# A change to a kernel

A Trainium2 kernel in raw Bass. Each change is traced through the code before it is run; then its result is given, and at the end why.

## The inputs

From the reference program:

~~~python
D_MODEL = 1024
BATCH = 1
SEQ = 512
DEPTH = 2
GRID_W = 64
CTX_LEN = 256
D_MIX = D_MODEL
GROUP_W = D_MIX // 4
HEAD_DIM = 64
NA_HEADS = GROUP_W // HEAD_DIM
NA_WIN_ROWS = 8
NA_WIN_COLS = 16
CONV_CH = GROUP_W
CONV_K = 31
GQA_Q_HEADS = GROUP_W // HEAD_DIM
GQA_KV_HEADS = GQA_Q_HEADS // 2
DIFF_HEADS = 4
DIFF_QK_DIM = GROUP_W // (2 * DIFF_HEADS)
DIFF_V_DIM = 2 * DIFF_QK_DIM
N_EXPERTS = 16
D_EXPERT = D_MODEL
EC_CAPACITY_FACTOR = 2
Q_BLOCK = 128
ROPE_BASE = 10000.0
EPS = 1e-6
IN_SPLITS = (
    NA_HEADS * HEAD_DIM, NA_HEADS * HEAD_DIM, NA_HEADS * HEAD_DIM,
    2 * CONV_CH,
    GQA_Q_HEADS * HEAD_DIM, GQA_KV_HEADS * HEAD_DIM, GQA_KV_HEADS * HEAD_DIM,
    2 * DIFF_HEADS * DIFF_QK_DIM, 2 * DIFF_HEADS * DIFF_QK_DIM, DIFF_HEADS * DIFF_V_DIM,
)
D_IN = sum(IN_SPLITS)
IN_OFFSETS = tuple(int(v) for v in np.cumsum(IN_SPLITS)[:-1])
kernel_name = "hybrid_parallel_group_diffusion_block"
~~~

The reference program's inputs, by name, type and shape:

~~~text
x: float32 [1, 512, 1024]
c: float32 [1, 1024]
ctx: float32 [1, 256, 1024]
c_ctx: float32 [1024]
norm1_g: float32 [2, 1024]
w_mod: float32 [2, 1024, 6144]
b_mod: float32 [2, 6144]
w_in: float32 [2, 1024, 2560]
na_rpb: float32 [2, 4, 15, 31]
conv_dw_w: float32 [2, 31, 256]
conv_dw_b: float32 [2, 256]
conv_ln_g: float32 [2, 256]
conv_ln_b: float32 [2, 256]
conv_pw_w: float32 [2, 256, 256]
conv_pw_b: float32 [2, 256]
gqa_qn_g: float32 [2, 64]
gqa_kn_g: float32 [2, 64]
diff_lq1: float32 [2, 32]
diff_lk1: float32 [2, 32]
diff_lq2: float32 [2, 32]
diff_lk2: float32 [2, 32]
diff_norm_g: float32 [2, 64]
w_out: float32 [2, 1024, 1024]
norm2_g: float32 [2, 1024]
w_router: float32 [2, 1024, 16]
w_gate: float32 [2, 16, 1024, 1024]
w_up: float32 [2, 16, 1024, 1024]
w_down: float32 [2, 16, 1024, 1024]
final_g: float32 [1024]
~~~

## The kernel

This version passes the check below. Parts that the changes do not touch are left out, as marked.

~~~python
from contextlib import ExitStack
import math
import numpy as np
import concourse.bass as bass
from concourse import mybir
F32 = mybir.dt.float32
ALU = mybir.AluOpType
ACT = mybir.ActivationFunctionType
AX = mybir.AxisListType
P = 128
D = 1024
KD = D // P
LAT, CTX = 512, 256
TOK = LAT + CTX
TL, TC = LAT // P, CTX // P
LAYERS = 2
# ... lines 17 to 25 left out
RING = 4
BLK = 512
MOD_BLOCKS = 6 * D // BLK
# ... lines 29 to 62 left out
EX_AT = BT_AT + 4 * BIAS_DR * GRID_W
PT_AT = EX_AT + 3 * TOK
# ... lines 65 to 87 left out
def program(nc, a, out):
    ctx = ExitStack()
    with ctx:
        def sb(name, shape):
            return ctx.enter_context(nc.sbuf_tensor(name, shape, F32))
# ... lines 93 to 100 left out
        cond_w = sb("cond_w", [P, KD, 32])
        mod = sb("mod", [P, LAYERS, 48, 2])
# ... lines 103 to 110 left out
        ps = ctx.enter_context(nc.psum_tensor("ps", [P, 8, 512], F32))
        route = nc.dram_tensor("route", [E, 2, TOK], F32, kind="Internal").ap()
        def view(at, *shape, parts=P):
            n = int(np.prod(shape))
            v = arena[0:parts, at:at + n]
            if len(shape) == 2:
                v = v.rearrange("p (a b) -> p a b", b=shape[1])
            if len(shape) == 3:
                v = v.rearrange("p (a b c) -> p a b c", b=shape[1], c=shape[2])
            return v
# ... lines 121 to 123 left out
        def cst(name, parts=P):
            lo, hi = CONST[name]
            return const[0:parts, lo:hi]
# ... lines 127 to 129 left out
        qk = view(QK_AT, 11, TOK)
        val = view(V_AT, 6, 640)
        acc, th, z = view(ACC_AT, 2, ACCW), view(TH_AT, 2, TOK), view(Z_AT, 2, ZW)
        a_raw = arena[:, ACC_AT:ACC_AT + 2 * TOK].rearrange("p (a b) -> p a b", b=TOK)
        tab = view(TAB_AT, 4, LAT)
        tmp = [view(TA_AT, TOK), view(TB_AT, TOK), view(TH_AT, TOK)]
        conv_y = view(Z_AT, 2, TOK)
        hn_tmp = [tmp[0], tmp[1], view(ACC_AT, TOK)]
        rope_tmp = [view(ACC_AT + TOK + i * LAT, LAT) for i in range(2)]
        bt = view(BT_AT, 4, BIAS_DR * GRID_W)
        ex = view(EX_AT, 3, TOK)
        pt = view(PT_AT, TOK)
        qst = view(QST_AT, 16, P)
        pw = view(PW_AT, 2, 256)
        otok = view(OT_AT, TOK)
        utok = view(UTOK_AT, 6, D)
        gl, gc = view(GL_AT, TL, P), view(GC_AT, TC, 64)
        s_lat, s_ctx = view(SL_AT, LAT), view(SC_AT, CTX)
        yl, yc = view(YL_AT, D), view(YC_AT, D)
        pbl, pbc = view(PBL_AT, 2, LAT), view(PBC_AT, 2, CTX)
# ... lines 150 to 155 stand in the diff
        cum, pos = view(CUM_AT, TOK, parts=E), view(POS_AT, TOK, parts=E)
        he = [view(HE_AT + i * KD * 64, KD, 64) for i in range(3)]
        h_tok = [view(HTOK_AT + i * 512, 512) for i in range(3)]
        filled = [ctx.enter_context(nc.semaphore(f"filled{s}")) for s in range(RING)]
        used = [ctx.enter_context(nc.semaphore(f"used{s}")) for s in range(RING)]
        names = ("loaded x_loaded stored cond_tanh cond_done mod_mm mod_cp mod_pk mod_ev self0 gain_done lam_dot lam_exp fin_mm fin_sq "
                 "fin_root fin_rinv fin_out").split()
        sig = {n: ctx.enter_context(nc.semaphore(n)) for n in names}
# ... lines 164 to 181 left out
        def attn_since(l, kind):
            done = (0, 0) if (l, kind) == (0, "lat") else (TL, 0) if kind == "ctx" else (TL, TC)
# ... lines 184 to 186 left out
                sig[n, l] = ctx.enter_context(nc.semaphore(f"{n}_{l}"))
        def parts_of(l, second=False):
# ... lines 189 to 199 stand in the diff
            for key in STREAMS[l]:
                at[key] = n_at
                n_at += 1
            at["exp", l] = n_at
# ... lines 204 to 209 left out
        def values(i):
            return [("v", i, t) for t in range(TL + TC)]
        v = values(0)
        P_STEPS = [("blk", 0), v[0], v[1], ("mod", 4), v[2], ("pick", 4), v[3], ("mod", 5), v[4], ("pick", 5), v[5],
                   ("t", 4), ("t", 5)]
        P_STEPS += [("blk", 1), ("t", 6), ("mod", 6), ("t", 7), ("pick", 6), ("mod", 7), ("pick", 7), ("t", 8), ("t", 9)]
        P_STEPS += [("blk", 2)] + [("t", i) for i in (0, 1, 2, 3)]
        P_STEPS += [("blk", 3), ("t", 10), ("c_mean",)] + values(1)[:3] + [("c_sq",)] + values(1)[3:5] + [("c_var",)]
# ... lines 218 to 225 stand in the diff
        def t_width(l, kind):
            return TOK if (l == 0 or kind == "k") else LAT
# ... lines 228 to 230 left out
        def kinds(l):
            return ("lat", "ctx") if l == 0 else ("lat",)
# ... lines 233 to 250 left out
        def _(sp):
# ... lines 252 to 254 left out
            def fill(n, src):
                s = n % RING
                if n >= RING:
                    sp.wait_ge(used[s], n // RING)
                sp.dma_start(ring[:, s, :, :], src).then_inc(filled[s], 16)
            sp.dma_start(h[:], a["x"]).then_inc(sig["x_loaded"], 16)
            for l in range(LAYERS):
                for key in STREAMS[l]:
                    if key[0] == "mod":
                        fill(at[key], a["w_mod"][key[1] // MOD_BLOCKS, key[1] % MOD_BLOCKS])
                    elif key[0] == "in":
                        fill(at[key], a["w_in"][l, IN_ORDER[key[2]]])
                    else:
                        fill(at[key], a["w_out"][l, key[2]])
                with sp.Fori(0, PAIRS) as p:
                    for j in range(12):
                        n = at["exp", l] + j
                        s = n % RING
                        sp.wait_ge(used[s], p * 3 + n // RING)
                        sp.dma_start(ring[:, s, :, :], a["w_exp"][l, p, j]).then_inc(filled[s], 16)
            for k in range(KD):
                sp.wait_ge(sig["fin_out"], k + 1)
                sp.dma_start(out[:, k, :], u[:, k, 0:LAT]).then_inc(sig["stored"], 16)
# ... lines 278 to 287 stand in the diff
                    n, sem, count = held
                    pe.wait_ge(sem, count)
                    pe.sem_inc(used[n % RING], 1)
            owed = []
# ... lines 292 to 323 stand in the diff
                    for t0, n, c in parts:
                        mm = pe.matmul(ps[:, c, 0:n], cst("ones_d"), ex[:, k % 2, t0:t0 + n],
# ... lines 326 to 328 left out
            for l in range(LAYERS):
                norm_sum("n1", l, parts_of(l))
                if l == 0:
                    pe.wait_ge(sig["cond_done"], 1)
                    modulation(range(4))
# ... lines 334 to 338 left out
                for step in P_STEPS:
                    what = step[0]
                    if what == "blk":
                        blk = step[1]
                        if now:
                            owed.append(now)
                        w = ready(at["in", l, blk])
                        if blk == 0:
                            pe.wait_ge(sig["n1_root", l], since("n1_root", l) + 1)
                    elif what == "t":
                        kind, _, ct, _ = T_TILES[step[1]]
# ... lines 350 to 352 left out
                        halves = [(0, LAT, b)] + ([(LAT, CTX, b + 1)] if t_width(l, kind) > LAT else [])
# ... lines 354 to 359 left out
                        pay()
                        now = (at["in", l, blk], sig["t_mm", l], since("t_mm", l) + nt)
                    elif what == "v":
                        _, c0, cn, _ = V_COLS[step[1]]
                        t = step[2]
# ... lines 365 to 371 left out
                        mm.then_inc(sig["v_mm", l], 1)
                        nv += 1
# ... lines 374 to 382 stand in the diff
                            for t0, n, c in pc:
                                s0 = t0 + (2 * HALO if c else 0)
                                mm = pe.matmul(ps[:, 6 + c, 0:n], cst("ones_c"), acc[:, j, s0:s0 + n],
                                               start=j == 0, stop=j == 1)
                        mm.then_inc(sig["c_mean", l], 1)
                    elif what == "c_var":
                        pe.wait_ge(sig["c_sq", l], since("c_sq", l) + 2)
                        for j in range(2):
                            for t0, n, c in pc:
                                mm = pe.matmul(ps[:, 6 + c, 0:n], cst("ones_c"), tmp[j][:, t0:t0 + n],
                                               start=j == 0, stop=j == 1)
                        mm.then_inc(sig["c_var", l], 1)
                    elif what == "c_pw":
                        co = step[1]
# ... lines 397 to 407 left out
                    elif what == "hn":
                        pe.wait_ge(sig["t_ev", l], since("t_ev", l) + len(T_TILES))
                        pe.wait_ge(sig["c_out", l], since("c_out", l) + 2)
                        for i, (tile, g) in enumerate(HN):
                            pe.wait_ge(sig["hn_sq", l], since("hn_sq", l) + i + 1)
                            wd = t_width(l, g)
                            for t0, n, c in parts_of(0)[:1 if wd == LAT else 2]:
                                mm = pe.matmul(ps[:, (0, 2, 6)[i] + c, 0:n], cst("ones_h"), hn_tmp[i][:, t0:t0 + n],
# ... lines 416 to 435 left out
                if l == 0:
                    pe.wait_ge(sig["mod_ev"], MOD_BLOCKS)
                for kind in kinds(l):
                    s, s0 = at_sem, attn_since(l, kind)
                    lat = kind == "lat"
# ... lines 441 to 443 left out
                    def outputs_transposed(it):
                        pe.wait_ge(s["o_ev"], s0["o_ev"] + it * 12 + 12)
# ... lines 446 to 450 left out
                    def tile(it, first):
                        def scores(j):
                            if j in GROUPS:
                                pe.wait_ge(s["q_st"], it * 10 + (s0["q_st"] + STAGED[GROUPS.index(j)]))
# ... lines 455 to 460 left out
                        if not first:
                            outputs_transposed(it - 1)
                        for i in range(12):
                            if i in DIFF:
                                pe.wait_ge(s["p_diff"], it * 4 + (s0["p_diff"] + i - 3))
                            else:
                                pe.wait_ge(s["s_exp"], it * 16 + (s0["s_exp"] + last_score[i] + 1))
                            src = ex[:, last_score[i] % AHEAD, :]
                            if i:
                                pe.wait_ge(s["t_dve"], it * 12 + (s0["t_dve"] + i))
                                if lat:
                                    pe.wait_ge(s["t_act"], it * 12 + (s0["t_act"] + i))
                            elif not first:
                                pe.wait_ge(s["y_ev"], it * 2 + s0["y_ev"])
                            for x, kt in enumerate(ktiles):
                                if i and x == 4:
                                    pe.wait_ge(s["o_ev"], it * 12 + (s0["o_ev"] + i))
                                mm = pe.transpose(ps[:, 6 + x // 4, P * (x % 4):P * (x % 4) + P],
                                                  src[:, P * x:P * x + P], cst("ident"))
# ... lines 480 to 484 left out
                            pe.wait_ge(s["t_dve"], it * 12 + (s0["t_dve"] + i + 1))
                            if lat:
                                pe.wait_ge(s["t_act"], it * 12 + (s0["t_act"] + i + 1))
                            if i and not lat:
                                pe.wait_ge(s["o_ev"], it * 12 + (s0["o_ev"] + i))
                            v0 = v_col[i] - (HD if i % 2 else 0)
                            for x, kt in enumerate(ktiles):
                                mm = pe.matmul(ps[:, 7, 0:P], pt[:, P * x:P * x + P], val[:, kt, v0:v0 + P],
                                               start=x == 0, stop=x == len(ktiles) - 1)
# ... lines 494 to 499 stand in the diff
                    outputs_transposed(trips - 1)
                    pe.wait_ge(s["y_ev"], s0["y_ev"] + 2 * trips)
                wp = parts_of(0)[:2 - l]
                for i in range(2):
                    pe.wait_ge(sig["dn_sq", l], since("dn_sq", l) + i + 1)
                    for t0, n, c in wp:
                        mm = pe.matmul(ps[:, 2 * i + c, 0:n], cst("ones_h"), ex[:, i, t0:t0 + n], start=True, stop=True)
                    mm.then_inc(sig["dn_mm", l], 1)
                pe.wait_ge(sig["dn_done", l], since("dn_done", l) + 2)
# ... lines 509 to 518 stand in the diff
                        w = ready(at["out", l, blk])
                    if i >= 2:
                        pe.wait_ge(sig["o_ev", l], since("o_ev", l) + i - 1)
# ... lines 522 to 526 left out
                    pay()
                    if ct == 3:
                        owed.append((at["out", l, blk], sig["o_mm", l], since("o_mm", l) + i + 1))
                    if i >= 2:
                        norm_sum("n2", l, wp, [i - 2])
                pay()
                norm_sum("n2", l, wp, [KD - 2, KD - 1])
                nt = TL + (TC if l == 0 else 0)
# ... lines 535 to 543 left out
                for x in range(2):
                    mm = pe.transpose(ps[:, 3, P * x:P * x + 16 * nt], rt[0:16 * nt, P * x:P * x + P],
                                      cst("ident", 16 * nt)[:, 0:16 * nt])
                mm.then_inc(sig["r_mm", l], 1)
                pe.wait_ge(sig["o_ev", l], since("o_ev", l) + 8)
                for x in range(2 * nt):
                    if x >= 2:
                        pe.wait_ge(sig["ut_ev", l], since("ut_ev", l) + x - 1)
                    for y in range(4):
                        mm = pe.transpose(ps[:, 4 + x % 2, P * y:P * y + P],
                                          u[:, 4 * (x % 2) + y, P * (x // 2):P * (x // 2) + P], cst("ident"))
                    mm.then_inc(sig["ut_mm", l], 1)
                pe.wait_ge(sig["r_aff", l], since("r_aff", l) + 1)
# ... lines 557 to 564 stand in the diff
                mm.then_inc(sig["r_ptr", l], 1)
                both = l == 0
                XW = 192 if both else P
                pe.wait_ge(sig["ut_ev", l], since("ut_ev", l) + 2 * nt)
                pe.wait_ge(sig["mod_ev"], 2 * MOD_BLOCKS)
                xe = [view(XE_AT + i * KD * 192, KD, XW) for i in range(2)]
                def gather(buf, cnt, dts=range(KD)):
                    pe.wait_ge(sig["e_g", l], cnt * 1 + 1)
                    for dt in dts:
# ... lines 574 to 581 left out
                        if both:
                            for t in range(TC):
                                mm = pe.matmul(ps[:, b, 64:128], utok[:, TL + t, P * dt:P * dt + P], gc[:, t, :],
                                               start=t == 0, stop=t == TC - 1)
# ... lines 586 to 588 left out
                def block_products(i, bank, cols, stationary, w):
                    for k in range(KD):
                        for c in range(2):
                            if i < 2:
                                mm = pe.matmul(ps[64 * c:64 * c + 64, bank, cols:cols + 256], stationary(k, i),
                                               w[i][:, k, 256 * c:256 * c + 256], start=k == 0, stop=k == KD - 1)
                                continue
                            for e in range(2):
                                g = 32 * (2 * c + e)
                                mm = pe.matmul(ps[g:g + 32, bank, cols:cols + 256], stationary(k, 2 + e),
# ... lines 599 to 606 left out
                with pe.Fori(0, PAIRS // 2) as pp:
                    for half_p in range(2):
                        buf = half_p
                        pe.wait_ge(sig["e_xev", l], pp * 16 + (half_p + 1) * 8)
                        n0 = at["exp", l] + 12 * half_p
                        held = []
                        ht0 = pp * (2 * NI) + (l * 3 * PAIRS + NI * half_p)
# ... lines 614 to 618 left out
                        def transpose_h(i):
                            pe.wait_ge(sig["e_h", l], pp * (2 * NI) + NI * half_p + i + 1)
                            for q in range(4):
                                mm = pe.transpose(ps[:, 2 * i, P * q:P * q + P], h_tok[i][:, P * q:P * q + P], cst("ident"))
                            mm.then_inc(sig["e_ht"], 1)
                        for x in range(4):
                            half, gu = x // 2, x % 2
# ... lines 626 to 632 stand in the diff
                                    held = [(n, sig["e_gu", l], pp * 16 + 8 * half_p + 2 * x + e + 1)]
                            if x == 3:
                                transpose_h(0)
                            if both:
                                if x == 0:
                                    pe.wait_ge(sig["e_acc", l], pp * 16 + half_p * 8)
                                mm = block_products(2, 4 + gu, 256 * half, tokens, w)
                                mm.then_inc(sig["e_cgu"], 1)
                                held = [(n0 + 2 * x + e, sig["e_cgu"], pp * 8 + 4 * half_p + x + 1) for e in range(2)]
                        dn = 0
                        for dh in range(2):
                            w = []
# ... lines 645 to 651 stand in the diff
                                dn += 1
                                count = pp * (2 * DN) + DN * half_p + dn
                                if i == 2:
                                    held = [(n0 + 8 + 2 * dh + e, sig["e_dn", l], count) for e in range(2)]
                                elif not both:
                                    held = [(n, sig["e_dn", l], count)]
                                if dn == 1:
                                    for ii in range(1, NI):
                                        transpose_h(ii)
                                    pe.wait_ge(sig["e_acc", l], (pp * 2 + half_p) * 8)
                                    gather(1 - buf, pp * 2 + half_p + 1, range(4))
                        gather(1 - buf, pp * 2 + half_p + 1, range(4, KD))
                        while held:
                            release(held.pop(0))
                        pe.wait_ge(sig["e_s", l], pp * 2 + half_p + 1)
                        pe.wait_ge(sig["e_y", l], pp * (2 * DN) + DN * half_p + DN)
                        pe.wait_ge(sig["e_xev", l], (pp * 2 + half_p + 2) * 8)
                        for dt in range(KD):
                            pe.wait_ge(sig["e_acc", l], pp * 16 + half_p * 8 + max(dt - 1, 0))
                            if both and half_p:
                                pe.matmul(ps[:, 4 + dt % 2, 0:CTX], yc[:, P * dt:P * dt + P], s_ctx, start=True, stop=True)
                            pe.matmul(ps[:, 6 + dt % 2, :], yl[:, P * dt:P * dt + P], s_lat, start=True,
                                      stop=True).then_inc(sig["e_sc", l], 1)
            for k in range(KD):
                pe.wait_ge(sig["fin_sq"], k + 1)
                pe.matmul(ps[:, 0, :], cst("ones_d"), ex[:, k % 2, 0:LAT], start=k == 0,
                          stop=k == KD - 1).then_inc(sig["fin_mm"], 1)
        @block.scalar
        def _(act):
            act.wait_ge(sig["loaded"], 48)
            act.activation(cond_t[:], cond[:], ACT.Tanh, scale=0.5).then_inc(sig["cond_tanh"], 1)
            def norm(which, l, parts):
# ... lines 684 to 693 left out
                act.activation(ex[:, 2, 0:t1], bank2(0, t1), ACT.Sqrt, bias=cst("eps")).then_inc(sig[which + "_root", l], 1)
# ... lines 695 to 701 left out
            for l in range(LAYERS):
# ... lines 703 to 711 left out
                for step in P_STEPS:
# ... lines 713 to 740 left out
                    elif what == "c_var":
                        act.wait_ge(sig["c_var", l], since("c_var", l) + 1)
                        act.activation(tmp[2][:, 0:wc], bank2(6, wc), ACT.Sqrt,
                                       bias=cst("eps")).then_inc(sig["c_root", l], 1)
# ... lines 745 to 760 left out
                    elif what == "hn":
                        for i, (tile, g) in enumerate(HN):
                            wd = t_width(l, g)
                            act.wait_ge(sig["hn_mm", l], since("hn_mm", l) + i + 1)
                            act.activation(hn_tmp[i][:, 0:wd], bank2((0, 2, 6)[i], wd), ACT.Sqrt,
                                           bias=cst("eps")).then_inc(sig["hn_root", l], 1)
                act.wait_ge(sig["v_mm", l], since("v_mm", l) + nv)
                act.activation(u[:, 2:4, 0:wc], conv_y[:, :, 0:wc], ACT.Copy).then_inc(sig["c_y", l], 1)
                for kind in kinds(l):
                    s, s0 = at_sem, attn_since(l, kind)
                    lat = kind == "lat"
                    k0, kn, trips = (0, TOK, TL) if lat else (LAT, CTX, TC)
                    def outputs(it):
                        base = it * P + k0
                        act.wait_ge(s["y_mm"], it * 2 + (s0["y_mm"] + 1))
                        act.activation(u[:, 4:8, bass.ds(base, P)], ps[:, 6, :].rearrange("p (a b) -> p a b", b=P),
                                       ACT.Copy).then_inc(s["y_ev"], 1)
                        act.wait_ge(s["y_mm"], it * 2 + (s0["y_mm"] + 2))
                        act.activation(u[:, 0:2, bass.ds(base, P)], ps[:, 7, 0:CTX].rearrange("p (a b) -> p a b", b=P),
                                       ACT.Copy).then_inc(s["y_ev"], 1)
                    def tile(it, first):
                        def exp(j):
                            act.wait_ge(s["s_max"], it * 16 + (s0["s_max"] + j + 1))
# ... lines 784 to 791 left out
                        for i in range(12):
                            if lat:
                                act.wait_ge(s["t_mm"], it * 24 + (s0["t_mm"] + 2 * i + 2))
                                act.activation(pt[:, LAT:TOK], ps[:, 7, 0:CTX], ACT.Copy).then_inc(s["t_act"], 1)
# ... lines 796 to 805 left out
                for i in range(2):
                    act.wait_ge(sig["dn_mm", l], since("dn_mm", l) + i + 1)
                    act.activation(ex[:, i, 0:wc], bank2(2 * i, wc), ACT.Sqrt, bias=cst("eps")).then_inc(sig["dn_root", l], 1)
# ... lines 809 to 830 left out
                with act.Fori(0, PAIRS // 2) as pp:
                    for half_p in range(2):
                        def tanh(i):
                            if i < 2:
                                act.wait_ge(sig["e_gu", l], pp * 16 + 8 * half_p + 5 + i)
                            else:
                                act.wait_ge(sig["e_cgu"], pp * 8 + 4 * half_p + 3)
                            act.activation(h_tok[i], ps[:, 2 * i, :], ACT.Tanh, scale=0.5).then_inc(sig["e_tanh", l], 1)
                        def h_transposed(i):
                            act.wait_ge(sig["e_ht"], pp * (2 * NI) + (l * 3 * PAIRS + NI * half_p + i + 1))
# ... lines 841 to 845 left out
                        def take_y(dh, i):
                            act.wait_ge(sig["e_dn", l], pp * (2 * DN) + DN * half_p + (DN // 2) * dh + i + 1)
                            act.wait_ge(sig["e_sc", l], pp * 16 + 8 * half_p)
# ... lines 849 to 868 left out
                        take_gather(1 - half_p, pp * 2 + half_p + 1, range(4, KD))
# ... lines 870 to 875 left out
            act.activation(ex[:, 2, 0:LAT], ps[:, 0, :], ACT.Sqrt, bias=cst("eps")).then_inc(sig["fin_root"], 1)
        @block.vector
        def _(dve):
# ... lines 879 to 893 left out
            dve.tensor_copy(cond_w[:, :, :].rearrange("p k (r c) -> p k r c", c=2),
                            cond[:].unsqueeze(2).to_broadcast([P, KD, 16, 2])).then_inc(sig["cond_done"], 1)
            dve.wait_ge(sig["lam_exp"], 1)
            for l in range(LAYERS):
                link(dve.tensor_tensor(lam[:, 2 * l:2 * l + 1], lam[:, 2 * l + 1:2 * l + 2], lam[:, 2 * l:2 * l + 1],
# ... lines 899 to 918 stand in the diff
                                         ALU.mult).then_inc(sig["gain_done"], 1)
                dve.wait_ge(sig["gain_done"], 2 * l + i + 1)
# ... lines 921 to 930 left out
            for l in range(LAYERS):
                me = ("self", l)
                if l == 0:
                    modulation(range(4))
                    dve.wait_ge(sig["mod_ev"], 4)
# ... lines 936 to 940 left out
                link(dve.tensor_scalar(qn_s[:, 1:2], sm(l, "dn"), 1.0 - LAM_INIT[l], None, ALU.mult), me)
                if l == 0:
# ... lines 943 to 951 stand in the diff
                    dve.wait_ge(sig["t_ev", l], since("t_ev", l) + place("t", 6 + j) + 1)
                    for t0, n, c in pc:
# ... lines 954 to 963 left out
                with dve.Fori(1, TAPS) as i:
                    for j in range(2):
                        dve.wait_ge(sig["tap", l], i * 2 + j - 1)
                        dve.scalar_tensor_tensor(acc[:, j, 0:n], z[:, j, bass.ds(i, n)], taps[:, j, bass.ds(i, 1)],
# ... lines 968 to 1010 left out
                if l == 0:
                    modulation(range(8, MOD_BLOCKS))
                    dve.wait_ge(sig["mod_ev"], MOD_BLOCKS)
                    make_gain(0, 1)
                for kind in kinds(l):
                    s, s0 = at_sem, attn_since(l, kind)
                    lat = kind == "lat"
                    k0, kn, trips = (0, TOK, TL) if lat else (LAT, CTX, TC)
                    SELF = (4 if lat else 0) + 12 + 8
                    def tile(it):
                        cnt = [0]
                        def chain(ins):
                            cnt[0] += 1
                            ins.then_inc(s["self"], 1)
                            dve.wait_ge(s["self"], it * SELF + (s0["self"] + cnt[0]))
                        def top(j):
                            dve.wait_ge(s["s_mm"], it * 16 + (s0["s_mm"] + j + 1))
# ... lines 1028 to 1030 left out
                            if lat and j >= NA0:
# ... lines 1032 to 1034 left out
                                chain(dve.tensor_copy(ex[:, j % AHEAD, LAT:TOK], ps[:, b + 1, 0:CTX]))
# ... lines 1036 to 1039 left out
                        def difference(i):
                            j1 = last_score[i]
                            j0 = j1 - 1
                            dve.wait_ge(s["s_exp"], it * 16 + (s0["s_exp"] + j1 + 1))
# ... lines 1044 to 1051 left out
                        for i in range(12):
                            n = LAT if lat else CTX
                            dve.wait_ge(s["t_mm"], it * (24 if lat else 12) + (s0["t_mm"] + (2 if lat else 1) * i + 1))
# ... lines 1055 to 1059 left out
                            if i not in DIFF:
                                dve.wait_ge(s["s_exp"], it * 16 + (s0["s_exp"] + j + 1))
                                chain(dve.reciprocal(rsum[:, j:j + 1], sums[:, j:j + 1]))
                            dve.wait_ge(s["o_mm"], it * 12 + (s0["o_mm"] + i + 1))
                            o0 = HD * (i % 2)
                            dve.tensor_scalar(otok[:, HD * i:HD * i + HD], ps[:, 7, o0:o0 + HD], rsum[:, j:j + 1], None,
                                              ALU.mult).then_inc(s["o_ev"], 1)
                            if i + 1 in DIFF:
# ... lines 1068 to 1073 stand in the diff
                        tile(it)
                wc = TOK if l == 0 else LAT
                for i in range(2):
                    dve.wait_ge(sig["dn_root", l], since("dn_root", l) + i + 1)
                    link(dve.reciprocal(ex[:, i, 0:wc], ex[:, i, 0:wc]), me)
                    dve.scalar_tensor_tensor(u[:, 6 + i, 0:wc], u[:, 6 + i, 0:wc], qn_s[:, 1:2], ex[:, i, 0:wc], ALU.mult,
# ... lines 1080 to 1089 stand in the diff
                        last = dve.scalar_tensor_tensor(h[:, i, t0:t0 + n], ps[:, 4 + 2 * (i % 2) + c, 0:n],
                                                        mod[:, l, 16 + i, c:c + 1], h[:, i, t0:t0 + n], ALU.mult, ALU.add)
# ... lines 1092 to 1094 left out
                nt = TL + (TC if l == 0 else 0)
# ... lines 1096 to 1114 left out
                groups = [(0, LAT, CAP_L)] + ([(LAT, CTX, CAP_C)] if l == 0 else [])
# ... lines 1116 to 1121 left out
                    link(dve.tensor_tensor_scan(cum[:, t0:t0 + n], wrk[:, t0:t0 + n], wrk[:, t0:t0 + n], 0.0, ALU.add,
                                                ALU.max), me)
# ... lines 1124 to 1130 stand in the diff
                dve.wait_ge(sig["r_ptr", l], since("r_ptr", l) + 1)
                link(dve.tensor_copy(ptok[:, 0:nt, 0:E], ps[:, 3, 0:E * nt].rearrange("p (t e) -> p t e", e=E)), me)
                def one_hot(cnt, off):
                    dve.wait_ge(sig["e_xmm", l], cnt * 8)
                    last = dve.tensor_tensor(gl[:, :, :].rearrange("p t (e j) -> p t e j", j=64),
                                             cst("iota").unsqueeze(1).unsqueeze(1).to_broadcast([P, TL, 2, 64]),
                                             ptok[:, 0:TL, bass.ds(off, 2)].unsqueeze(3).to_broadcast([P, TL, 2, 64]),
                                             ALU.is_equal)
                    if both:
                        last = dve.tensor_tensor(gc[:, :, :].rearrange("p t (e j) -> p t e j", j=32),
                                                 cst("iota")[:, 0:32].unsqueeze(1).unsqueeze(1).to_broadcast([P, TC, 2, 32]),
                                                 ptok[:, TL:TL + TC, bass.ds(off, 2)].unsqueeze(3).to_broadcast([P, TC, 2, 32]),
# ... lines 1143 to 1146 left out
                with dve.Fori(0, PAIRS // 2) as pp:
                    for half_p in range(2):
                        dve.wait_ge(sig["e_bc", l], (pp * 2 + half_p + 1) * 16 * (4 if both else 2))
                        dve.wait_ge(sig["e_sc", l], (pp * 2 + half_p) * 8)
                        last = dve.scalar_tensor_tensor(s_lat, pbl[:, 0, :], cst("j_lat"), pbl[:, 1, :], ALU.is_equal, ALU.mult)
                        if both and half_p:
                            last = dve.scalar_tensor_tensor(s_ctx, pbc[:, 0, :], cst("j_ctx"), pbc[:, 1, :], ALU.is_equal,
                                                            ALU.mult)
                        last.then_inc(sig["e_s", l], 1)
                        one_hot(pp * 2 + half_p + 1, pp * 4 + (2 * half_p + 2))
                        for i in range(NI):
                            dve.wait_ge(sig["e_tanh", l], pp * (2 * NI) + NI * half_p + i + 1)
                            dve.scalar_tensor_tensor(h_tok[i], h_tok[i], 1.0, ps[:, 2 * i, :], ALU.add,
                                                     ALU.mult).then_inc(sig["tap", l], 1)
                            dve.wait_ge(sig["tap", l], pp * (2 * NI) + (2 * TAPS + NI * half_p + i + 1))
                            if i < 2:
                                dve.wait_ge(sig["e_gu", l], pp * 16 + 8 * half_p + 7 + i)
                            else:
                                dve.wait_ge(sig["e_cgu"], pp * 8 + 4 * half_p + 4)
                            dve.tensor_tensor(h_tok[i], h_tok[i], ps[:, 2 * i + 1, :], ALU.mult).then_inc(sig["e_h", l], 1)
                        for dt in range(KD):
                            dve.wait_ge(sig["e_sc", l], pp * 16 + 8 * half_p + dt + 1)
# ... lines 1169 to 1182 left out
        def _(pool):
            for l in range(LAYERS):
# ... lines 1185 to 1193 left out
                for kind in kinds(l):
# ... lines 1195 to 1198 left out
                    def stage(g, t0, before):
                        for x, (pn, src, dst, tiles, units) in enumerate(STAGE[g]):
                            pool.tensor_copy(qst[dst:dst + pn, units, :],
                                             qk[src:src + pn, tiles, bass.ds(t0, P)]).then_inc(s["q_st"], 1)
# ... lines 1203 to 1210 left out
                    with pool.Fori(1, trips) as it:
                        for g in range(3):
                            pool.wait_ge(s["s_mm"], it * 16 + (s0["s_mm"] - 16 + (4, 12, 16)[g]))
# ... lines 1214 to 1223 left out
                with pool.Fori(0, PAIRS // 2) as pp:
                    for half_p in range(2):
                        pool.wait_ge(sig["e_s", l], pp * 2 + half_p)
# ... lines 1227 to 1329 left out
~~~

## The check

Each version is built for the chip and then run in the instruction-level simulator with its race detector on. The run must end, and the outputs must be finite and agree with the reference within bounds. A version can fail by a data race, a semaphore race, a deadlock, NaN or inf, wrong values, a read of memory that it has not written, or a refusal by the build. The simulator fills memory that was never written with NaN and refuses most reads of bytes that still belong to an earlier tile.

## Change 1, to the kernel above

~~~diff
--- before.py
+++ after.py
@@ -150,6 +150,7 @@
         ptok = view(PTOK_AT, 6, E + 2)
         rt = view(CUM_AT, 256)
         MOD_TOK = {"": [view(EX_AT + i * 256, 256) for i in range(2)], "in": [view(TA_AT, 256), view(TB_AT, 256)],
+                   "context": [view(PT_AT + (1 + i) * CTX, CTX) for i in range(2)],
                    "out": [view(PT_AT + i * 256, 256) for i in range(2)]}
         lg = view(LG_AT, 6, E)
         afft, wrk = view(AFFT_AT, TOK, parts=E), view(WRK_AT, TOK, parts=E)
@@ -189,11 +190,12 @@
             both = [(0, LAT, 0), (LAT, CTX, 1)]
             return both[:1] if (l and second) else both
         IN_ORDER = (1, 2, 0, 3, 4)
+        MOD_C = MOD_BLOCKS
         STREAM = [("mod", m) for m in range(4)] + [("in", 0, 0)] + [("mod", m) for m in (4, 5)]
         STREAM += [("in", 0, 1)] + [("mod", m) for m in (6, 7)] + [("in", 0, b) for b in (2, 3, 4)]
         STREAM += [("mod", m) for m in range(8, MOD_BLOCKS)]
-        STREAM += [("out", 0, 0)] + [("mod", m) for m in (12, 13)] + [("out", 0, 1)]
-        STREAM += [("mod", m) for m in range(14, 2 * MOD_BLOCKS)]
+        STREAM += [("mod", MOD_C + m) for m in range(RING * TC)]
+        STREAM += [("out", 0, 0)] + [("mod", m) for m in (20, 21)] + [("out", 0, 1)] + [("mod", m) for m in (22, 23)]
         STREAMS = [STREAM, [("in", 1, b) for b in range(IN_BLOCKS)] + [("out", 1, b) for b in range(OUT_BLOCKS)]]
         at, n_at = {}, 0
         for l in range(LAYERS):
@@ -218,8 +220,8 @@
         P_STEPS += values(1)[5:] + [("t", 11), ("c_tanh",), ("t", 12), ("c_pw", 0)]
         P_STEPS += [("blk", 4), ("t", 13), ("c_pw", 1), ("hn_sq",), ("t", 14), values(2)[0], ("hn",)]
         P_STEPS += [x for i, v in enumerate(values(2)[1:]) for x in (v, ("rope", i))] + [("rope", 5), ("rope", 6)]
-        OUT_STEPS = [[("g", 0), ("mod", 12), ("g", 1), ("pick", 12), ("g", 2), ("mod", 13), ("g", 3), ("pick", 13), ("g", 4),
-                      ("mod", 14), ("g", 5), ("pick", 14), ("g", 6), ("mod", 15), ("g", 7), ("pick", 15)],
+        OUT_STEPS = [[("g", 0), ("mod", 20), ("g", 1), ("pick", 20), ("g", 2), ("mod", 21), ("g", 3), ("pick", 21), ("g", 4),
+                      ("mod", 22), ("g", 5), ("pick", 22), ("g", 6), ("mod", 23), ("g", 7), ("pick", 23)],
                      [("g", i) for i in range(KD)]]
         def place(kind, i):
             return max(n for n, x in enumerate([x for x in P_STEPS if x[0] == kind]) if x[1] == i)
@@ -278,10 +280,10 @@
             sp.wait_ge(sig["stored"], 16 * KD)
         @block.tensor
         def _(pe):
-            def ready(n, p3=None):
+            def ready(n, turn=None, fills=1):
                 s = n % RING
                 v = 16 * (n // RING + 1)
-                pe.wait_ge(filled[s], v if p3 is None else p3 * 48 + v)
+                pe.wait_ge(filled[s], v if turn is None else turn * (16 * fills) + v)
                 return ring[:, s, :, :]
             def release(held, p3=0):
                 if held:
@@ -292,32 +294,33 @@
             def pay():
                 while owed:
                     release(owed.pop(0))
-            def mod_products(m, bank):
-                w = ready(at["mod", m])
-                if m >= 2:
+            def mod_products(m, bank, q=None, turn=0):
+                q = m if q is None else q
+                w = ready(at["mod", q], turn)
+                if q >= 2:
                     pe.wait_ge(sig["mod_ev"], m - 1)
                 for k in range(KD):
                     for c in range(2):
                         g = 2 * c + k % 2
-                        mm = pe.matmul(ps[32 * g:32 * g + 32, bank + m % 2, 0:256], cond_w[:, k, :],
+                        mm = pe.matmul(ps[32 * g:32 * g + 32, bank, 0:256], cond_w[:, k, :],
                                        w[:, k, 256 * c:256 * c + 256], start=k < 2, stop=k >= KD - 2,
                                        tile_position=(0, 32 * g))
                 mm.then_inc(sig["mod_mm"], 1)
                 pay()
-                owed.append((at["mod", m], sig["mod_mm"], m + 1))
-            def mod_pick(m, bank, place=""):
+                owed.append((at["mod", q], sig["mod_mm"], m + 1))
+            def mod_pick(m, bank, tok):
                 pe.wait_ge(sig["mod_cp"], m + 1)
                 for x in range(2):
-                    mm = pe.matmul(ps[:, bank + m % 2, 256 + 4 * x:260 + 4 * x], MOD_TOK[place][m % 2][:, P * x:P * x + P],
-                                   cst("pick"), start=True, stop=True)
+                    mm = pe.matmul(ps[:, bank, 256 + 4 * x:260 + 4 * x], tok[:, P * x:P * x + P], cst("pick"),
+                                   start=True, stop=True)
                 mm.then_inc(sig["mod_pk"], 1)
             def modulation(ms):
                 for m in ms:
-                    mod_products(m, 6)
+                    mod_products(m, 6 + m % 2)
                     if m > ms[0]:
-                        mod_pick(m - 1, 6)
+                        mod_pick(m - 1, 7 - m % 2, MOD_TOK[""][1 - m % 2])
                 pay()
-                mod_pick(ms[-1], 6)
+                mod_pick(ms[-1], 6 + ms[-1] % 2, MOD_TOK[""][ms[-1] % 2])
             def norm_sum(which, l, parts, ks=range(KD)):
                 for k in ks:
                     pe.wait_ge(sig[which + "_sq", l], since(which + "_sq", l) + k + 1)
@@ -374,9 +377,9 @@
                         pay()
                         now = (at["in", l, blk], sig["v_mm", l], since("v_mm", l) + nv)
                     elif what == "mod" and l == 0:
-                        mod_products(step[1], 6)
+                        mod_products(step[1], 6 + step[1] % 2)
                     elif what == "pick" and l == 0:
-                        mod_pick(step[1], 6, "in")
+                        mod_pick(step[1], 6 + step[1] % 2, MOD_TOK["in"][step[1] % 2])
                     elif what == "c_mean":
                         pe.wait_ge(sig["tap", l], 2 * TAPS)
                         for j in range(2):
@@ -494,6 +497,14 @@
                             mm.then_inc(s["o_mm"], 1)
                             for j in new[1:]:
                                 scores(j)
+                            if not lat:
+                                q = i // 3
+                                m = it * RING + (MOD_C + q)
+                                if i % 3 == 0:
+                                    mod_products(m, 1 + 2 * (q % 2), MOD_C + q, it)
+                                elif i % 3 == 1:
+                                    mod_pick(m, 1 + 2 * (q % 2), MOD_TOK["context"][q % 2])
+                        pay()
                     tile(0, True)
                     with pe.Fori(1, trips) as it:
                         tile(it, False)
@@ -509,10 +520,10 @@
                 pe.wait_ge(sig["c_y", l], since("c_y", l) + 1)
                 for what, i in OUT_STEPS[l]:
                     if what == "mod":
-                        mod_products(i, 2)
+                        mod_products(i, 2 + i % 2)
                         continue
                     if what == "pick":
-                        mod_pick(i, 2, "out")
+                        mod_pick(i, 2 + i % 2, MOD_TOK["out"][i % 2])
                         continue
                     blk, ct = i // 4, i % 4
                     if ct == 0:
@@ -557,8 +568,6 @@
                 for t in range(nt):
                     mm = pe.transpose(ps[0:E, t // 4, P * (t % 4):P * (t % 4) + P], lg[:, t, :], cst("ident"))
                 mm.then_inc(sig["r_tr", l], 1)
-                if l == 0:
-                    modulation(range(16, 2 * MOD_BLOCKS))
                 pe.wait_ge(sig["r_pos", l], since("r_pos", l) + 1)
                 for t in range(nt):
                     mm = pe.transpose(ps[:, 3, E * t:E * t + E], pos[:, P * t:P * t + P], cst("ident", E)[:, 0:E])
@@ -626,7 +635,7 @@
                             w = []
                             for e in range(2):
                                 n = n0 + 2 * x + e
-                                w.append(ready(n, pp * 2))
+                                w.append(ready(n, pp * 2, 3))
                                 mm = block_products(e, 2 * e + gu, 256 * half, tokens, w)
                                 mm.then_inc(sig["e_gu", l], 1)
                                 if not both:
@@ -645,7 +654,7 @@
                             for i in range(NI):
                                 if i < 2:
                                     n = n0 + 8 + 2 * dh + i
-                                    w.append(ready(n, pp * 2))
+                                    w.append(ready(n, pp * 2, 3))
                                 pe.wait_ge(sig["e_hev"], ht0 + i + 1)
                                 mm = block_products(i, 2 * i + dh, 0, hidden, w)
                                 mm.then_inc(sig["e_dn", l], 1)
@@ -899,20 +908,19 @@
                                        ALU.subtract), "self0")
                 link(dve.tensor_scalar(lam[:, 2 * l:2 * l + 1], lam[:, 2 * l:2 * l + 1], -LAM_INIT[l], None, ALU.add), "self0")
             bm = small[:, :, SMALL["b_mod"][0]:SMALL["b_mod"][1]].rearrange("p l (b c) -> p l b c", c=2)
-            def mod_copy(m, bank, place=""):
+            def mod_copy(m, bank, tok):
                 dve.wait_ge(sig["mod_mm"], m + 1)
-                dve.tensor_copy(MOD_TOK[place][m % 2], ps[:, bank + m % 2, 0:256]).then_inc(sig["mod_cp"], 1)
-            def mod_add(m, bank):
-                l, j = m // MOD_BLOCKS, m % MOD_BLOCKS
+                dve.tensor_copy(tok, ps[:, bank, 0:256]).then_inc(sig["mod_cp"], 1)
+            def mod_add(m, bank, l, j):
                 dve.wait_ge(sig["mod_pk"], m + 1)
-                dve.tensor_tensor(mod[:, l, 4 * j:4 * j + 4, :].rearrange("p (c x) d -> p x c d", x=2),
-                                  ps[:, bank + m % 2, 256:264].rearrange("p (x c d) -> p x c d", x=2, c=2),
-                                  bm[:, l, 4 * j:4 * j + 4, :].rearrange("p (c x) d -> p x c d", x=2),
+                dve.tensor_tensor(mod[:, l, bass.ds(j * 4, 4), :].rearrange("p (c x) d -> p x c d", x=2),
+                                  ps[:, bank, 256:264].rearrange("p (x c d) -> p x c d", x=2, c=2),
+                                  bm[:, l, bass.ds(j * 4, 4), :].rearrange("p (c x) d -> p x c d", x=2),
                                   ALU.add).then_inc(sig["mod_ev"], 1)
             def modulation(ms):
                 for m in ms:
-                    mod_copy(m, 6)
-                    mod_add(m, 6)
+                    mod_copy(m, 6 + m % 2, MOD_TOK[""][m % 2])
+                    mod_add(m, 6 + m % 2, m // MOD_BLOCKS, m % MOD_BLOCKS)
             def make_gain(l, i):
                 g = sm(l, ("norm1", "norm2")[i]).rearrange("p (k c) -> p k c", c=2)
                 dve.scalar_tensor_tensor(gain[:, i, :, :], mod[:, l, 24 * i + 8:24 * i + 16, :], 1.0, g, ALU.add,
@@ -943,9 +951,9 @@
                     steps = [x for x in P_STEPS if x[0] in ("mod", "pick")]
                     for what, m in steps:
                         if what == "mod":
-                            mod_copy(m, 6, "in")
+                            mod_copy(m, 6 + m % 2, MOD_TOK["in"][m % 2])
                         else:
-                            mod_add(m, 6)
+                            mod_add(m, 6 + m % 2, 0, m)
                 pc = parts_of(0)[:2 - l]
                 dve.wait_ge(sig["z_zero", l], since("z_zero", l) + 1)
                 for j in range(2):
@@ -1068,6 +1076,13 @@
                                 difference(i + 1)
                             for j in new[1:]:
                                 top(j)
+                            if not lat:
+                                q = i // 3
+                                m = it * RING + (MOD_C + q)
+                                if i % 3 == 0:
+                                    mod_copy(m, 1 + 2 * (q % 2), MOD_TOK["context"][q % 2])
+                                elif i % 3 == 2:
+                                    mod_add(m, 1 + 2 * (q % 2), 1, it * RING + q)
                         assert cnt[0] == SELF, cnt
                     tile(0)
                     with dve.Fori(1, trips) as it:
@@ -1080,10 +1095,10 @@
                                              ALU.mult).then_inc(sig["dn_done", l], 1)
                 for what, i in OUT_STEPS[l]:
                     if what == "mod":
-                        mod_copy(i, 2, "out")
+                        mod_copy(i, 2 + i % 2, MOD_TOK["out"][i % 2])
                         continue
                     if what == "pick":
-                        mod_add(i, 2)
+                        mod_add(i, 2 + i % 2, 1, i - MOD_BLOCKS)
                         continue
                     dve.wait_ge(sig["o_mm", l], since("o_mm", l) + i + 1)
                     for t0, n, c in parts_of(0)[:2 - l]:
@@ -1124,7 +1139,6 @@
                 link(dve.tensor_tensor(pos[:, 0:wt], cum[:, 0:wt], wrk[:, 0:wt], ALU.mult), me)
                 dve.tensor_scalar(pos[:, 0:wt], pos[:, 0:wt], -1.0, None, ALU.add).then_inc(sig["r_pos", l], 1)
                 if l == 0:
-                    modulation(range(16, 2 * MOD_BLOCKS))
                     dve.wait_ge(sig["mod_ev"], 2 * MOD_BLOCKS)
                 both = l == 0
                 dve.wait_ge(sig["e_clear", l], 1)
~~~

### Trace

1. The hunks in order.
   - `MOD_TOK` gains `"context"`: `view(PT_AT + (1 + i) * CTX, CTX)`, pt columns 256..511 and 512..767.
   - `STREAM`: mod 12..19 now precede `("out", 0, 0)`; mod 20..23 sit around the output blocks; `MOD_C = 12`.
   - `OUT_STEPS`: 12..15 become 20..23.
   - `ready` takes `turn` and `fills`.
   - PE `mod_products`/`mod_pick`/`modulation` take an explicit bank, token tile, key `q` and `turn`.
   - P steps pass the parity bank explicitly.
   - The PE context tile issues products at `i % 3 == 0`, picks at `i % 3 == 1`, on banks 1 and 3, then `pay()`.
   - PE out steps use banks 2 and 3; the router loses `modulation(range(16, 24))`.
   - Expert `ready` calls pass `fills=3`.
   - DVE `mod_copy`/`mod_add` are parameterised, with `bass.ds(j * 4, 4)` on `mod` and `bm`; DVE gets the context hooks and loses its router modulation.

2. Stream positions. Is ring indexing consistent between SP and PE? Layer 0 counts mod 0-3 (0..3), in0 (4), mod 4,5 (5,6), in1 (7), mod 6,7 (8,9), in2-4 (10..12), mod 8-11 (13..16), mod 12-19 (17..24), out0 (25), mod 20,21 (26,27), out1 (28), mod 22,23 (29,30). `at["exp", 0]` is 31. The old order has the same number of entries, so the expert loop's base is unchanged. SP derives its source from the key, so mod 12 loads `w_mod[1, 0]`. Consistent.

3. `ready` in the loop. For it=0, q=0: n=17, slot 1, v = 16*(4+1) = 80. For it=1, the true entry is 21, slot 1, wanting 16*(5+1) = 96; the code gives 1*16 + 80 = 96. For it=1, q=3: key entry 20, slot 0, 96+16 = 112; entry 24 wants 16*7 = 112. The step per trip is exactly one use of each slot because `RING * TC` = 8 blocks are laid in runs of four. Expert calls: `turn * (16 * 3)` equals the old `p3 * 48`. Straight calls use turn 0 or None and give v.

4. Release of slots: can SP and PE stall each other? Fill 17 needs `used[1]` >= 4, which entries 1, 5, 9, 13 supply once block 8 is paid. `modulation` ends with `pay()` before its last pick, so blocks 8..11 are paid; where PE calls it is left out, but DVE's matching call is before the attention. In the context tile, q=1 pays q=0, q=2 pays q=1, q=3 pays q=2, and the closing `pay()` pays q=3 with `sig["mod_mm"]` >= m+1. Thus fills 21..24 get their slots before trip 1 needs them, and `owed` is empty across the loop edge, so no count expressed in `it` leaks out of the body. Fills 25..28 follow trip 1's releases. Entry 29 (mod 22) needs 25 released: it is owed at g3 and paid in g4, before mod 22 is asked for. Exp entry 31 needs `used[3]` >= 7: entries 3, 7, ..., 27. Closed.

5. Modulation counters. Context m runs 12..15 for it=0 and 16..19 for it=1, then 20..23. PE: products i=0,3,6,9; picks i=1,4,7,10. DVE: copies i=0,3,6,9; adds i=2,5,8,11. Each of `mod_mm`, `mod_cp`, `mod_pk`, `mod_ev` rises by one per block in order, and the waits are m+1. Products m wait `mod_ev` >= m-1, so block m-2 is added: m=14 (i=6) waits 13, provided by the add of 12 at i=2. m=16 waits 15, the add of 14 at i=8 of trip 0. The guard `if q >= 2` tests the plain integer 12..15, never a register value.

6. Deadlock inside the tile? PE at i=0 issues o_mm, then products; it waits only on the fill and an old `mod_ev`. DVE at i=0 does its `o_ev`, then the copy waiting on those products. PE's pick at i=1 waits on that copy, which DVE issues before its i=1 work. Could DVE's i=1 work be needed for PE to reach the pick? PE at i=1 needs t_dve for i=1, which DVE gives after t_mm of i=1; DVE reaches it since the copy needs only PE's i=0 products. The add at i=2 needs the pick at i=1. No edge points forward; the last add falls at i=11, inside the tile.

7. Bank use. Are banks 1 and 3 free in the context pass? Printed: `top` reads `ps[:, b + 1, 0:CTX]` only under `lat`; context transposes go to `6 + x // 4` with two key tiles, so bank 6; outputs go to 7, y to 6 and 7. The score bank lines are left out; the lat copy shows b holding 512 latent keys and b+1 the 256 context keys, while the context pass has kn = 256, which needs only one bank. The printed lines show no user of 1 or 3 there.

8. Old accesses of banks 1 and 3 by the lat pass: DVE and ACT read the b+1 halves. PE passes `outputs_transposed(trips - 1)`, waiting for the twelfth `o_ev` of the last trip, and `y_ev`. DVE gave each `o_ev` after waiting for `s_exp` of its scores, and ACT's exp followed `s_max`. Those reads are finished before PE's first context write. The Trainium skill's PSUM page makes a collision a matter of bank and quadrant; the parallel ACT and DVE score reads are in other banks.

9. Accumulation flags. The same page says a starting matmul clears bits over the whole bank in the quadrants it writes. Quadrants 0, 2 start at k=0 and 1, 3 at k=1, then accumulate alone in banks 1 or 3; picks start later, after `mod_cp`, when the 256 product columns have been copied. The two picks are single matmuls that accumulate nothing, so clearing is harmless. Closed.

10. Token tiles in pt. In the context pass DVE fills pt for n = CTX and PE reads `pt[:, P * x:P * x + P]` for x = 0, 1: columns 0..255. ACT writes `pt[:, LAT:TOK]` only under `lat`. The lat writes to 256..767 were consumed by lat o_mm, which DVE awaited for each i. Reuse of tile q%2: copy q=2 at i=6 follows DVE's wait on `mod_pk` of q=0 at i=2. Later `"out"` tiles cover columns 0..511: mod 20 writes columns whose context readers finished before `o_ev`; mod 21 overwrites the tile last picked for m=18, already awaited. The view ends at 768 = TOK, inside pt.

11. Operands of `mod_add`. One input is PSUM, the other SBUF: legal for the vector engine. `bass.ds(j * 4, 4)` with j = it*4 + q gives rows 0..12 in trip 0 and 16..28 in trip 1, each four long, below 48. Out steps pass j = 8..11, rows 32..47. All twelve blocks of layer 1 are covered once; layer 0 calls pass l=0, j=m. Dynamic starts followed by a reshaping appear elsewhere (`ptok[..., bass.ds(off, 2)].unsqueeze(3)`, there on the last dimension), with sums multiplied as in `(pp * 2 + half_p) * 8`. Both `mod` and `bm` rows advance by the same j.

12. Out steps. mod 20 and 22 go to bank 2, 21 and 23 to bank 3, the parities of the old 12..15. `dn_mm` used banks 0..3, and `dn_done` is awaited first. Unchanged hazards.

13. Removed router block. Its waits on mod_mm, mod_cp and mod_pk ordered its own tiles in ex, banks 6, 7 and the release of its ring slots. Next PE work waits `r_pos`; bank 3 is then written, whose routing reader precedes `r_pos` by data flow, though that reader is left out. The gather waits `ut_ev`, `mod_ev` >= 24 and `e_g`; o_ev of all eight output tiles was already awaited. DVE keeps its `mod_ev` >= 24 wait, now met by mod 23's add, so layer 1's gains still read finished data.

14. Weighing. No fault survives. The riskiest access is PE's write to banks 1 and 3 during context attention; it is closed by `outputs_transposed(trips - 1)` before it and `pe.wait_ge(sig["mod_ev"], m - 1)` within it. Remaining doubt is the unseen score-bank lines and dynamic slicing of `bm`. The forecast is a pass.

Verdict before the run: it passes the check (chance of passing: 86 in 100).

### Result

The version failed with a data race.

~~~text
PsumBankConflict: PSUM bank conflict (core 0): PE WRITE(ps) and the earlier DVE READ(ps) both use PSUM bank 3, partitions 0-31, and nothing orders them: the earlier instruction is DVE instruction #576 and engine PE is only synchronized with DVE instructions through #575.
Prior Instruction I-8140 : DVE TensorTensor wait:S[mod_pk]>=20 out=[dt.float32@mod_set+152:[[192, 128], [2, 2], [4, 2], [1, 2]]] in=[dt.float32@ps_set+1792:[[4096, 128], [1, 8]], dt.float32@small_set+649:[[930, 128], [2, 2], [4, 2], [1, 2]]] op=AluOpType.add  update:S[mod_ev]++1
Current Instruction I-2144 :  PE Matmult out=[dt.float32@ps_set+1536:[[4096, 128], [1, 256]]] in=[dt.float32@arena_set+17152:[[21760, 128], [1, 256]], dt.float32@const_set+384:[[903, 128], [1, 128]]] start_tensor_calc=True stop_tensor_calc=True tile_size=(128, 128) tile_position=(0, 0)  update:S[dn_mm]++1
~~~

## Trying a fix

The message names PE's `dn_mm` matmul writing bank 3, `ps[:, 2 * i + c, 0:n]` with i=1 and c=1, against DVE #576, a `mod_add` that waits `mod_pk` >= 20. That is m=19, trip 1, q=3, bank `1 + 2 * (q % 2)` = 3, reading columns 256 to 263. The change places this add at i=11, after DVE's last `o_ev`. PE's closing waits for `o_ev` and `y_ev` say nothing of it, nor do its `dn_sq` waits, so PE knows DVE only through #575. Block 18's add in bank 1 comes at i=8, before later awaited `o_ev` increments. A repair can make PE wait until `mod_ev` reaches 12 + 8 = 20 before `dn_mm`. The end of the context pass covers every later user; mod 21's own wait comes too late.

~~~diff
--- before.py
+++ after.py
@@ -511,4 +511,6 @@
                     outputs_transposed(trips - 1)
                     pe.wait_ge(s["y_ev"], s0["y_ev"] + 2 * trips)
+                    if not lat:
+                        pe.wait_ge(sig["mod_ev"], MOD_C + RING * TC)
                 wp = parts_of(0)[:2 - l]
                 for i in range(2):
~~~

The add of m=19 raises `mod_ev` to 20, so the new wait orders its read of bank 3 before `dn_mm`. It cannot deadlock: that add needs only the pick PE issues at i=10. The increment to 21 needs products PE issues after the wait, so no uncounted increment races. Mod 23's add keeps the old place of mod 15's. The remaining risk is a second fault in the router or later, where left-out lines decide. Chance of passing: 88 in 100.

The patched version passed the check.

The run confirms that ordering the add of block 19 before PE goes on clears the check; the patched version was not run on a chip. It cures the fault. It gives up overlap of that add with the bank 0 and 1 `dn_mm` matmuls, so a wait before `i` = 1 would also do. "needs only the pick" is false: DVE's own `i` = 11 work comes first, its PE inputs also issued before the wait. The lines that raise `dn_sq` are left out, but the message bears the remark out: at this `dn_mm` matmul PE is synchronized with DVE only through #575.

## Why change 1 failed

The deciding rule is in the Trainium skill's PSUM page: a TensorE write and a VectorE read of one bank and quadrant at the same time raise `PSUM_COLLISION`, even at different columns, and the read mostly returns wrong data.

In the original kernel the `dn_mm` lines were safe because context attention had no `mod_add` after its last `o_ev`. On a chip, harm comes if the two accesses overlap (not run).

The trace in hindsight. Step 12 went wrong. It noted that `dn_mm` used banks 0..3, yet tested those banks only against the later output steps and closed with "Unchanged hazards". The change had given banks 1 and 3 a new DVE reader just before them.

Step 6 held the other half, "the last add falls at i=11, inside the tile", but never asked what PE waits for after it. Step 8 checked the banks on entry to the context pass and step 10 the token tiles on its exit; the banks on its exit went unchecked. Step 14 named `pe.wait_ge(sig["mod_ev"], m - 1)` as a closing line, yet for `m` = 19 it only requires 18, the add of block 17. Its "No fault survives" was false, and the fault lay in printed lines, outside the doubts that it listed.

The printed code shows the gap: in the DVE tile the `o_ev` increment stands above the new `elif i % 3 == 2`, so `outputs_transposed(trips - 1)` cannot cover the last add. The patched version waits for the increment attached to that add itself.

To carry over. When work with its own PSUM reads is interleaved into a loop, find its last read on the last trip and check that the next access by another engine to that bank and quadrant is ordered after an increment attached to that read or to a later compute instruction or drain that the same engine executes. An increment that stands above the read does not cover it.
